# A change to a kernel

A Trainium2 kernel in raw Bass. Each change is traced through the code before it is run; then its result is given, and at the end why.

## The inputs

From the reference program:

~~~python
D_MODEL = 1024
BATCH = 1
SEQ = 512
DEPTH = 2
GRID_W = 64
Q_BLOCK = 128
ROPE_THETA = 10000.0
EPS = 1e-6
GQA_HEADS = 8
GQA_KV_HEADS = 2
GQA_GROUP = GQA_HEADS // GQA_KV_HEADS
GQA_HEAD_DIM = 64
GQA_WIDTH = GQA_HEADS * GQA_HEAD_DIM
GQA_KV_WIDTH = GQA_KV_HEADS * GQA_HEAD_DIM
MLA_HEADS = 8
MLA_Q_RANK = 256
MLA_KV_RANK = 128
MLA_NOPE_DIM = 64
MLA_ROPE_DIM = 32
MLA_V_DIM = 64
MLA_QK_DIM = MLA_NOPE_DIM + MLA_ROPE_DIM
MLA_WIDTH = MLA_HEADS * MLA_V_DIM
MIX_WIDTH = GQA_WIDTH + MLA_WIDTH
IN_SIZES = (GQA_WIDTH, GQA_KV_WIDTH, GQA_KV_WIDTH, MLA_Q_RANK, MLA_KV_RANK + MLA_ROPE_DIM)
IN_WIDTH = sum(IN_SIZES)
IN_OFFSETS = tuple(int(v) for v in np.cumsum(IN_SIZES)[:-1])
MEM_TOKENS = 256
MEM_HEADS = 4
MEM_HEAD_DIM = 128
MEM_WIDTH = MEM_HEADS * MEM_HEAD_DIM
N_EXPERTS = 16
EXPERT_FF = 512
EC_CAPACITY_FACTOR = 2
CTX_LEN = 256
N_GROUPS = 4
GROUP_W = D_MODEL // N_GROUPS
HEAD_DIM = 64
N_HEADS = GROUP_W // HEAD_DIM
NA_WIN_ROWS = 8
NA_WIN_COLS = 16
def setup_inputs(seed=0):
    out = dict(first_inputs(seed))
    for name, value in second_inputs(seed + 1).items():
        if name != "x":
            out[name + "_2"] = value
    return out
def setup_inputs(seed=0):
    import zlib
    import numpy as np
    out = dict(_drawn_inputs(seed))
    spreads = {}
    factors = {'gqa_q_norm': 3.982,
     'gqa_k_norm': 3.686,
     'mla_q_norm': 3.524,
     'out_norm_gqa': 2.927,
     'out_norm_mla': 3.155,
     'ln_mem': 8.0,
     'ln_mem_kv': 8.0,
     'ln_ffn': 3.695,
     'ln_final': 2.809,
     'norm1_g_2': 7.996,
     'norm2_g_2': 4.569,
     'na_rpb_2': 41.251,
     'sgu_ln_g_2': 8.0,
     'sgu_ln_b_2': 8.0,
     'sgu_b_2': 8.0,
     'diff_lq1_2': 8.0,
     'diff_lk1_2': 8.0,
     'diff_lq2_2': 8.0,
     'diff_lk2_2': 8.0,
     'diff_subln_g_2': 64.0,
     'final_g_2': 9.061}
    for name, (base, spread) in spreads.items():
        noise = np.random.default_rng([zlib.crc32(name.encode()), seed]).standard_normal(out[name].shape)
        drawn = base * np.exp(spread * noise) if base else spread * noise
        out[name] = __import__('jax').numpy.asarray(drawn.astype(out[name].dtype))
    for name, factor in factors.items():
        out[name] = (out[name] * factor).astype(out[name].dtype)
    return out
~~~

## The kernel

This version passes the check below. Parts that the changes do not touch are left out, as marked.

~~~python
import math
from contextlib import ExitStack
import numpy as np
import concourse.bass as bass
from concourse import mybir
from concourse.alu_op_type import AluOpType as ALU
F32 = mybir.dt.float32
F32R = mybir.dt.float32r
ACT = mybir.ActivationFunctionType
AX = mybir.AxisListType.X
ADD, MUL, SUB, MAX = ALU.add, ALU.mult, ALU.subtract, ALU.max
P = 128
D = 1024
KD = D // P
T = 512
TB = T // P
CT = 256
L = 2
# ... lines 19 to 22 left out
EXPERTS, CAP, FF = 16, 64, 512
# ... lines 24 to 31 left out
TURN, VALUES = 3, 5
# ... lines 33 to 114 left out
    slots = np.tile(np.arange(CAP, dtype=f), (P, 1))
# ... lines 116 to 143 left out
BLOCKS = {}
# ... lines 145 to 151 left out
    lead, (rows, cols) = a.shape[:-2], a.shape[-2:]
    parts = []
# ... lines 154 to 159 left out
ENGINES = ("tensor_step", "vector_step", "scalar_step", "pool_step")
class Steps:
    def __init__(self, known, sems):
        self.known, self.sems, self.at = known, sems, {}
    def put(self, key, value):
        assert key not in self.at, key
        self.at[key] = value
    def after(self, key):
        sem, value = self.known[key] if self.known is not None else ("tensor_step", 1)
        return self.sems[sem], value
class Done:
    def __init__(self, steps, name):
        self.steps, self.name, self.count = steps, name, 0
    def __call__(self, *keys):
        self.count += 1
        for key in keys:
            self.steps.put(key, (self.name, self.count))
        return self.steps.sems[self.name], 1
    def meet(self, name):
# ... lines 179 to 182 left out
        return [(self.steps.sems[o], value) for o, value in others if value > 0]
class Ring:
    def __init__(self, steps, name, slots):
        self.steps, self.name, self.slots, self.n, self.owner, self.former = steps, name, slots, 0, {}, None
    def take(self, key):
        slot = self.n % len(self.slots)
        self.n += 1
        self.former = self.free(self.owner[slot]) if slot in self.owner else None
# ... lines 191 to 199 stand in the diff
    ctx = ExitStack()
    with ctx:
        def sem(name):
            return ctx.enter_context(nc.semaphore(name))
        tensor_step, vector_step, scalar_step, pool_step = (sem(n) for n in ENGINES)
        sems = dict(zip(ENGINES, (tensor_step, vector_step, scalar_step, pool_step)))
        st = Steps(known, sems)
        after = st.after
# ... lines 208 to 215 left out
        def sb(name, n, dtype=F32, stack=ctx):
            return stack.enter_context(nc.sbuf_tensor(name, [P, n], dtype))
# ... lines 218 to 220 left out
        X = sb("x", KD * T)[:, :].rearrange("p (k t) -> p k t", k=KD)
# ... lines 222 to 225 left out
        def rounded(name, at, n):
            with ExitStack() as place:
                if at:
                    sb(f"below_{name}", at, stack=place)
# ... lines 230 to 236 stand in the diff
        def v1(name, l=None, k=0, rows=P):
            c = V1[name if l is None else (name, l)] + k
            return vec1[0:rows, c:c + 1]
        class Carve:
# ... lines 241 to 253 left out
            def rounded(self, name, *dims):
                at = self.at
                self(*dims)
# ... lines 257 to 264 stand in the diff
            chunks.append((key, src, dims))
        def packed(key, name, lead, i, *dims):
            at, n = BLOCKS[name][i]
# ... lines 268 to 351 left out
        for n, key in enumerate(load_order):
# ... lines 353 to 362 left out
            if is_ff(key):
                splits += 1
                if splits > 2:
                    for z in range(2):
# ... lines 367 to 377 stand in the diff
        def turned(S, u):
            return S["PT"][u[4]] if isinstance(S["PT"], list) else S["PT"]
# ... lines 380 to 411 left out
        LAM = [c(8) for _ in range(L)]
# ... lines 413 to 415 left out
        for l in range(L):
            c = Carve(base2)
            H = c(KD, T + CT)
# ... lines 419 to 428 left out
            b = dict(H=H, YG=Y2, **{n: c.rounded(f"na_{n}{l}", 2, T + CT) for n in ("QH", "QL", "KH", "KL")}, V=c(6, 256),
                     MASK=com["AC"].slots[0], ZERO=com["AC"].slots[1][:, 0:1], BM=Ring(st, "BM" + t, com["SQ"].slots), **com)
            b.update(paired(c, t, T + CT, 4, (2, 2), [com["N"]]))
# ... lines 432 to 440 stand in the diff
            c = Carve(base2 + 2 * KD * (T + CT))
            b.update(H=c(KD, T + CT), **common(c, f".ff{l}", 2, 2))
# ... lines 443 to 448 left out
        def units(kind, l, pairs, blocks, heads=2):
            return [(kind, l, j, q, h) for j in pairs for q in range(blocks) for h in range(heads)]
# ... lines 451 to 453 left out
            return [pu + (h,) for h in range(1 if pu[0] == "x" else 2)]
        NG = 4 * TB
# ... lines 456 to 463 stand in the diff
            sems[name] = sem(name)
            st.put(key, (name, 16))
            return sems[name]
        small = {key: small_sem(key) for key in [("mats",), ("vec1",), ("vec2",), ("ctx",)]
# ... lines 468 to 479 left out
        def _(eng):
# ... lines 481 to 506 left out
            def tile(key, lhs, rhs, n=T, rows=P, free=(), ring=PB, needs=()):
                o = ring.take(key)[0:rows, 0:n]
                if ring.former:
                    eng.wait_ge(*after(ring.former))
                for k, (a, b) in enumerate(zip(lhs, rhs)):
                    if needs:
                        eng.wait_ge(*after(needs[k]))
                    i = mm(o, a, b, k == 0, k == len(lhs) - 1)
                i.then_inc(*done(("out", key), *free))
            def norm_sum(tag, S, k, nk, ones, n=T, ring=PO):
# ... lines 517 to 533 left out
                i.then_inc(*done(S["SQ"].free((tag, k)), *((("out", ("ms", tag)),) if k == nk - 1 else ())))
            def norm_sums(tag, S, ks, nk, ones, n=T, ring=PO):
                for k in ks:
# ... lines 537 to 551 stand in the diff
                    if PO.former:
# ... lines 553 to 559 stand in the diff
                for c in range(blocks):
                    for h, u in enumerate(us):
                        i = mm(o[rows * h:rows * h + rows, q * P:(q + 1) * P], V(u, c), turned(S, u).get(u)[:, c, :], c == 0, c == blocks - 1)
                i.then_inc(*done(*[turned(S, u).free(u) for u in us], *((("out", okey),) if last else ())))
# ... lines 564 to 568 left out
            def shares(okey, S, nq, heads):
                eng.wait_ge(*after(("rs", okey)))
                o = take_bank(("rb", okey))
                r = S["RS"].get(okey)
                rows = P // heads
                for q in range(nq):
                    for h in range(heads):
                        i = mm(o[rows * h:rows * h + rows, q * P:(q + 1) * P], r[:, q * heads + h:q * heads + h + 1].broadcast_to([P, rows]), mat("ident"))
                i.then_inc(*done(("out", ("rb", okey)), S["RS"].free(okey)))
            def attend_blocks(pus, S, score, V, blocks, okey, nq, between=None, turn_lag=1, value_lag=2):
                for i in range(len(pus) + value_lag):
# ... lines 580 to 586 left out
                    if value_lag <= i:
                        pu = pus[i - value_lag]
                        us = heads_of(pu)
                        last = pu[3] == nq(pu) - 1
# ... lines 591 to 609 stand in the diff
                if l == 0:
# ... lines 611 to 678 left out
                        tile(("S", u), [S["QM"].get((l, h))[0:QK, q * P:q * P + P]], [S["KM"].get((l, h))[0:QK, :]],
                             free=(S["QM"].free((l, h)), S["KM"].free((l, h))) if q == TB - 1 else ())
# ... lines 681 to 720 left out
                H = S["H"]
# ... lines 722 to 730 left out
                    tile(("S", pu + (0,)), [S["QT"][:, j, q * P:q * P + P]], [S["KT"][:, j, :]], n=CT)
# ... lines 732 to 744 left out
                H = S["H"]
# ... lines 746 to 890 left out
            for l in range(L):
                S = B["four", l]
                H = S["H"]
# ... lines 894 to 988 left out
                def beside(g):
                    return lambda i: out_proj(g, range(2 * i - 2, 2 * i)) if 1 <= i <= KD // 2 else None
# ... lines 991 to 1007 left out
                S = B["df", l]
# ... lines 1009 to 1041 stand in the diff
                S = B["ff", l]
                parts = (("", slice(0, T), T, "n2x"), ("c", slice(T, T + CT), CT, "n2c"))[:1 + both]
# ... lines 1044 to 1079 left out
        def _(eng):
# ... lines 1081 to 1087 left out
            def squares(tag, S, srcs, n=T, needs=None):
                for k, a in enumerate(srcs):
                    if needs:
                        eng.wait_ge(*after(needs(k)))
                    r, key = (S["AC"], tag) if k == 0 and summed_first(tag) else (S["SQ"], (tag, k))
                    s = r.take(key)
                    if r.former:
                        eng.wait_ge(*after(r.former))
                    act(s[:, 0:n], a, ACT.Square).then_inc(*done(("sq", tag, k)))
# ... lines 1097 to 1105 left out
            def copy(dst, key, src, *keys, ring=PB, **k):
                eng.wait_ge(*after(("out", key)))
                act(dst, src, **k).then_inc(*done(ring.free(key), *keys))
            def keys_down(u, S, blocks):
                ring = turned(S, u)
                pt = ring.take(u)
                if ring.former:
                    eng.wait_ge(*after(ring.former))
                for part in range(0, blocks, 4):
                    n = min(4, blocks - part)
                    key = ("T", u, part)
                    eng.wait_ge(*after(("out", key)))
                    act(pt[:, part:part + n, :], PB.get(key)[:, 0:n * P].rearrange("p (c q) -> p c q", c=n)).then_inc(*done(PB.free(key), ("pt", u, part)))
# ... lines 1119 to 1133 left out
            def shares(okey, S, nq):
                b = S["RB"].take(okey)
                if S["RB"].former:
                    eng.wait_ge(*after(S["RB"].former))
                copy(b[:, 0:nq * P], ("rb", okey), PB.get(("rb", okey))[:, 0:nq * P], ("rbc", okey))
            def attend_blocks(pus, S, one, blocks, okey, nq, between=None, turn_lag=1, value_lag=2):
                for i in range(len(pus) + value_lag):
                    if between:
                        between(i)
                    if turn_lag <= i < len(pus) + turn_lag and len(heads_of(pus[i - turn_lag])) == 2:
                        keys_down(heads_of(pus[i - turn_lag])[0], S, blocks(pus[i - turn_lag]))
                    if i < len(pus):
# ... lines 1146 to 1159 stand in the diff
                S = B["mix", l]
                H, tag = S["H"], ("mix", l)
# ... lines 1162 to 1164 left out
                def high(t):
                    eng.wait_ge(*after(("rope", l, t)))
                    act(S["H5R"][:, t, :], S["TA"].get(("g", l, t))).then_inc(*done(("high5", l, t)))
# ... lines 1168 to 1229 left out
                H = S["H"]
# ... lines 1231 to 1317 left out
            for l in range(L):
                both = l == 0
                S = B["four", l]
                H = S["H"]
# ... lines 1322 to 1396 left out
                def na_exps(pu):
# ... lines 1398 to 1402 left out
                    for u in heads_of(pu):
                        eng.wait_ge(*after(("nb", u)))
                        p, at = S["PR"].get(u), 2 * pu[3] + u[4]
                        src = p if pu[0] == "n" else PB.get(("Sc", u))[:, 0:CT]
                        act(p if pu[0] == "n" else p[:, 0:CT], src, ACT.Exp, bias=S["ST"].get(u)[:, 0:1], scale=-1.0,
                            accum_out=r[:, at:at + 1]).then_inc(*done(*((PB.free(("Sc", u)),) if pu[0] == "nc" else ()), S["ST"].free(u), ("e", u)))
                attend_blocks(na_blocks(l), S, na_exps, lambda pu: 6 if pu[0] == "n" else 2, okey, lambda pu: TB if pu[0] == "n" else 2)
                for other in meet(("df", l)):
                    eng.wait_ge(*other)
# ... lines 1412 to 1467 stand in the diff
                S = B["ff", l]
                def high(n):
                    kind, s, i = order[n]
# ... lines 1471 to 1475 left out
                    act(a, weights[slot_of[key]][:, :]).then_inc(*done(("high", key)))
# ... lines 1477 to 1515 left out
        def _(eng):
# ... lines 1517 to 1537 left out
            def apply(tag, S, src, dst, gains, names, n=T, ring=PO, frees=()):
                y = rstd(tag, S, ring, n)
                for k in range(len(src)):
                    keys = names(k) + ((S["Y"].free(tag),) if k == len(src) - 1 else ()) + (tuple(frees[k]) if frees else ())
                    stt(dst[k], src[k], gains(k), y, MUL, MUL).then_inc(*done(*keys))
# ... lines 1543 to 1548 left out
                    eng.tensor_reduce(s[:, 0:1], PB.get(("S", u))[:, 0:n], AX, MAX, negate=True).then_inc(*done(("nb", u)))
            def keys_down(u, S, blocks):
                ring = turned(S, u)
                pt = ring.take(u)
                if ring.former:
                    eng.wait_ge(*after(ring.former))
                for part in range(0, blocks, 4):
                    n = min(4, blocks - part)
                    key = ("T", u, part)
                    eng.wait_ge(*after(("out", key)))
                    eng.tensor_copy(pt[:, part:part + n, :], PB.get(key)[:, 0:n * P].rearrange("p (c q) -> p c q", c=n)).then_inc(*done(PB.free(key), ("pt", u, part)))
# ... lines 1560 to 1566 stand in the diff
                eng.wait_ge(*after(("rbc", okey)))
                tt(dst, PO.get(okey)[:, 0:w], S["RB"].get(okey)[:, 0:w], MUL).then_inc(*done(PO.free(okey), S["RB"].free(okey), key))
                eng.wait_ge(vector_step, done.count)
            def attend_blocks(pus, S, first, blocks, okey, nq, dst, between=None, turn_lag=1, value_lag=2):
                for i in range(len(pus) + value_lag + 1):
# ... lines 1572 to 1579 left out
                    if turn_lag <= i < len(pus) + turn_lag:
                        pu = pus[i - turn_lag]
# ... lines 1582 to 1612 stand in the diff
                for other in meet(tag):
# ... lines 1614 to 1648 left out
                R, E, K = slice(64, 96), slice(96, 128), S["KR"]
# ... lines 1650 to 1685 left out
                H = S["H"]
# ... lines 1687 to 1693 left out
                H = S["H"]
# ... lines 1695 to 1714 left out
                E = slice(0, EXPERTS)
# ... lines 1716 to 1831 left out
            for l in range(L):
# ... lines 1833 to 1923 left out
                def na_tops(pu):
                    for u in heads_of(pu):
# ... lines 1926 to 1933 left out
                            eng.tensor_reduce(s[:, 0:1], PB.get(("Sc", u))[:, 0:CT], AX, ALU.min).then_inc(*done(("nb", u)))
# ... lines 1935 to 1937 left out
                        eng.tensor_tensor_reduce(p[:, 0:T], PB.get(("S", u)), S["BM"].get(u), 1.0, 3.0e38, ADD, ALU.min,
                                                 s[:, 0:1]).then_inc(*done(PB.free(("S", u)), S["BM"].free(u)))
                        eng.wait_ge(vector_step, done.count)
                        eng.wait_ge(*after(("out", ("Sc", u))))
                        eng.tensor_tensor_reduce(p[:, T:T + CT], PB.get(("Sc", u))[:, 0:CT], S["ZERO"].broadcast_to([P, CT]), 1.0, s[:, 0:1], ADD, ALU.min,
                                                 s[:, 0:1]).then_inc(*done(PB.free(("Sc", u)), ("nb", u)))
                def beside(g):
                    return lambda i: add_out(g, range(2 * i - 2, 2 * i)) if 1 <= i <= KD // 2 else None
                attend_blocks(na_blocks(l), S, na_tops, lambda pu: 6 if pu[0] == "n" else 2, okey, lambda pu: TB if pu[0] == "n" else 2,
                              lambda pu: (S["YG"][:, pu[2], 0:T], ("y2", l, 1, pu[2], 0)) if pu[0] == "n" else (S["YG"][:, pu[2], T:T + CT], ("y2", l, 1, pu[2], 1)),
                              beside(2))
                for other in meet(("df", l)):
# ... lines 1950 to 2014 stand in the diff
                S = B["ff", l]
                def low(n):
                    kind, s, i = order[n]
# ... lines 2018 to 2021 left out
                    eng.wait_ge(*after(("high", key)))
# ... lines 2023 to 2053 left out
        def _(eng):
# ... lines 2055 to 2063 left out
                eng.tensor_tensor(a, S[ring].get(rkey)[0:rows, :], tab_c[0:rows, :], MUL).then_inc(*done(("ta", rkey)))
# ... lines 2065 to 2072 left out
                        eng.tensor_tensor(a, a, S["SQ"].get((tag, k))[:, 0:n], ADD).then_inc(*done(S["SQ"].free((tag, k)), *((("summed", tag),) if k == KD - 2 else ())))
# ... lines 2074 to 2085 left out
                    eng.tensor_tensor(q, q, S["TAB"][64:96, 2, :], MUL).then_inc(*done(("qc", l, h)))
# ... lines 2087 to 2103 left out
            for l in range(L):
# ... lines 2105 to 2128 left out
                for n in range(len(us)):
                    if n + 1 < len(us):
                        fetch(n + 1)
                    eng.wait_ge(*after(("bl", us[n])))
                    b = S["BM"].get(us[n])
                    eng.tensor_tensor(b, S["MASK"], b, SUB).then_inc(*done(("bm", us[n])))
                    eng.wait_ge(pool_step, done.count)
                for other in meet(("df", l)):
# ... lines 2137 to 2144 stand in the diff
                        cosine(("dqr", l, n, j), (l, n, j), S, S["TAB"][:, 0, :])
                add_squares(S, [(("n2x", l), T), (("n2c", l), CT)][:2 - l])
# ... lines 2147 to 2154 left out
    one = np.zeros((P, N1), f)
    two = np.zeros((P, N2), f)
    def put(dst, at, a):
        dst[:, at:at + a.shape[1]] = a
# ... lines 2159 to 2200 left out
    _, steps = program(None)
# ... lines 2202 to 2205 left out
~~~

## The check

Each version is built for the chip and then run in the instruction-level simulator with its race detector on. The run must end, and the outputs must be finite and agree with the reference within bounds. A version can fail by a data race, a semaphore race, a deadlock, NaN or inf, wrong values, a read of memory that it has not written, or a refusal by the build. The simulator fills memory that was never written with NaN and refuses most reads of bytes that still belong to an earlier tile. The race detector takes semaphore waits and drains, with what follows from them, as order. Queue order serves between TensorE's matmuls and transposes, except in the row-tile case below; on another engine it does not order a compute instruction's write after an earlier compute instruction's read, whatever the distance. It also counts as data races, when nothing orders them, two engines on one PSUM bank and 32-partition quadrant, reads included; two matmuls from different row tiles of one tiling mode into one bank and quadrant; and two Pool instructions in which different Q7 cores both read or both write the same 16 partitions, the cores being counted from each operand's start partition. A wait on an engine's compute instruction covers its earlier compute instructions. Most reads of SBUF or PSUM bytes last written under another tensor's name are refused, padding included.

## Change 1, to the kernel above

~~~diff
--- before.py
+++ after.py
@@ -191,9 +191,20 @@
         self.owner[slot] = key
         self.steps.put(("slot", self.name, key), slot)
         return self.slots[slot]
+    def take_pair(self, key):
+        self.n += self.n % 2
+        slot = self.n % len(self.slots)
+        self.n += 2
+        formers = [self.free(self.owner[i]) for i in (slot, slot + 1) if i in self.owner]
+        self.owner[slot] = self.owner[slot + 1] = key
+        self.steps.put(("slot", self.name, key), slot)
+        return self.pairs[slot // 2], formers
     def get(self, key):
         known = self.steps.known
         return self.slots[0 if known is None else known[("slot", self.name, key)]]
+    def get_pair(self, key):
+        known = self.steps.known
+        return self.pairs[0 if known is None else known[("slot", self.name, key)] // 2]
     def free(self, key):
         return ("free", self.name, key)
 def build(nc, A, known):
@@ -230,7 +241,8 @@
                 return sb(name, n, F32R, stack=place)
         HH, HL, *HIDS = [rounded(name, KEPT + i * KD * (T + CT), KD * (T + CT))[:, :].rearrange("p (k t) -> p k t", k=KD)
                          for i, name in enumerate(("tokens_high", "tokens_low", "hidden_0", "hidden_1"))]
-        banks = [ctx.enter_context(nc.psum_tensor(f"bank_{i}", [P, 512], F32)) for i in range(8)]
+        pairs = [ctx.enter_context(nc.psum_tensor(f"banks_{i}", [P, 1024], F32)) for i in range(4)]
+        banks = [pairs[i // 2][:, 512 * (i % 2):512 * (i % 2) + 512] for i in range(8)]
         def mat(name, k=P, m=P):
             i = MATS.index(name) * P
             return mats[0:k, i:i + m]
@@ -257,8 +269,9 @@
                 return self.shaped(rounded(name, at, self.at - at)[:, :], dims)
             def ring(self, name, n, *dims):
                 return Ring(st, name, [self(*dims) for _ in range(n)])
-        PB = Ring(st, "PB", [b[:, :] for b in banks[0:6]])
-        PO = Ring(st, "PO", [b[:, :] for b in banks[6:8]])
+        PB = Ring(st, "PB", banks[0:6])
+        PB.pairs = [p[:, :] for p in pairs[0:3]]
+        PO = Ring(st, "PO", banks[6:8])
         W = Ring(st, "W", [w[:, :] for w in weights])
         chunks = []
         def chunk(key, src, *dims):
@@ -367,11 +380,9 @@
                         holder[4 + 2 * ((splits - 1) % 2) + z] = SPLIT[key[1]].free(key)
         used = []
         def common(c, tag, sq=3, sums=1):
-            return dict(SQ=c.ring("SQ" + tag, sq, T), Y=c.ring("Y" + tag, 2, T), N=c(T), AC=c.ring("AC" + tag, sums, T))
+            parts = dict(SQ=c.ring("SQ" + tag, sq, T), Y=c.ring("Y" + tag, 2, T), N=c(T), SUMS=c(sums, T))
+            return dict(parts, AC=Ring(st, "AC" + tag, [parts["SUMS"][:, i, :] for i in range(sums)]))
         summed_first = lambda tag: tag[0] in ("mem", "moe", "fin1", "fin2", "n2x", "n2c") or tag in (("mix", 1), ("n1x", 1), ("n1c", 1))
-        def attention(c, tag, nk, p_slots, t_slots):
-            return dict(PR=c.ring("PR" + tag, p_slots, nk), PT=c.ring("PT" + tag, t_slots, nk // P, P),
-                        ST=c.ring("ST" + tag, 6, 16))
         def paired(c, tag, nk, p_slots, t_slots, spread=None):
             return dict(RB=Ring(st, "RB" + tag, spread) if spread else c.ring("RB" + tag, 1, T), RS=c.ring("RS" + tag, 3, 8), PR=c.ring("PR" + tag, p_slots, nk),
                         PT=[c.ring(f"PT{h}" + tag, n, nk // P, P) for h, n in enumerate(t_slots)], ST=c.ring("ST" + tag, 6, 1))
@@ -432,9 +443,10 @@
             B["na", l] = b
             c = Carve(base3)
             t = f".df{l}"
-            b = dict(H=H, YG=Y2, Q=c(T + CT), KZ=c(4, T + CT), V=c(6, 256), TAB=c(2, T),
-                     QR=c.ring("QR" + t, 1, T), TA=c.ring("TA" + t, 1, T), TBB=c(T), **com)
-            b.update(attention(c, t, T + CT, 4, 4))
+            b = dict(H=H, YG=Y2, **{n: c.rounded(f"df_{n}{l}", 2, T + CT) for n in ("QH", "QL", "KH", "KL")}, V=c(6, 256), TAB=com["SUMS"],
+                     QR=Ring(st, "QR" + t, com["SQ"].slots), TA=c.ring("TA" + t, 1, T), TBB=c(T), **com)
+            b.update(RB=c.ring("RB" + t, 1, T), RS=c.ring("RS" + t, 3, 8), PR=c.ring("PR" + t, 4, T + CT),
+                     PT=c.ring("PT" + t, 3, 6, P), ST=c.ring("ST" + t, 6, 8))
             B["df", l] = b
             c = Carve(base2 + 4 * KD * (T + CT))
             b = dict(HH=HH, HL=HL, HID=Ring(st, f"HID{l}", HIDS), RT=c.ring(f"RT{l}", 2, T + CT))
@@ -456,8 +468,13 @@
         PREP_AT = [NG - 4, NG - 2] + [NG + 4 * j + 2 * h for j in range(3) for h in range(2)]
         def na_blocks(l):
             return blocks_of("n", l, range(2), TB) + (blocks_of("nc", l, range(2), 2) if l == 0 else [])
-        def df_units(l, j):
-            return units("d", l, [j], TB) + (units("dc", l, [j], 2) if l == 0 else [])
+        def df_units(l):
+            return [u for j in range(2) for u in units("d", l, [j], TB) + (units("dc", l, [j], 2) if l == 0 else [])]
+        DF_LAG, DF_POST = 2, (5, 6, 7, 8)
+        def df_ends(u):
+            return u[4] == 1 and u[3] == (TB if u[0] == "d" else 2) - 1
+        def df_okey(u):
+            return ("o" + u[0], u[1], u[2])
         block = ctx.enter_context(nc.Block())
         def small_sem(key):
             name = "load_" + "_".join(str(x) for x in key)
@@ -537,15 +554,23 @@
                     norm_sum(tag, S, k, nk, ones, n, ring)
             def turn(u, S, blocks, ready="p"):
                 eng.wait_ge(*after((ready, u)))
-                pk = (u, 0) if u[0] in ("d", "dc") else u
-                p = S["PR"].get(pk)
+                p = S["PR"].get(u)
                 for part in range(0, blocks, 4):
                     o = PB.take(("T", u, part))
                     if PB.former:
                         eng.wait_ge(*after(PB.former))
                     for c in range(part, min(part + 4, blocks)):
                         i = tr(o[:, (c - part) * P:(c - part + 1) * P], p[:, c * P:(c + 1) * P])
-                    i.then_inc(*done(("out", ("T", u, part)), *((S["PR"].free(pk),) if part + 4 >= blocks else ())))
+                    i.then_inc(*done(("out", ("T", u, part)), *((S["PR"].free(u),) if part + 4 >= blocks else ())))
+            def turn_wide(u, S, blocks):
+                eng.wait_ge(*after(("p", u)))
+                p = S["PR"].get((u, 0))
+                o, formers = PB.take_pair(("T", u))
+                for former in formers:
+                    eng.wait_ge(*after(former))
+                for c in range(blocks):
+                    i = tr(o[:, c * P:(c + 1) * P], p[:, c * P:(c + 1) * P])
+                i.then_inc(*done(("out", ("T", u)), S["PR"].free((u, 0))))
             def values(us, S, V, blocks, okey, first, last, q):
                 if first:
                     PO.take(okey)
@@ -553,7 +578,7 @@
                         eng.wait_ge(*after(PO.former))
                 o = PO.get(okey)
                 for u in us:
-                    for part in range(0, blocks, 4):
+                    for part in range(0, blocks, 4) if u[0] not in ("d", "dc") else (0,):
                         eng.wait_ge(*after(("pt", u, part)))
                 n = len(us)
                 rows = P // n
@@ -591,19 +616,6 @@
                         values(us, S, V, blocks(us[0]), okey(pu), pu[3] == 0, last, pu[3])
                         if last:
                             shares(okey(pu), S, nq(pu), len(us))
-            def attend(us, S, score, V, blocks, okey, nq, between=None, turn_lag=TURN, value_lag=VALUES):
-                for i in range(len(us) + value_lag):
-                    if between:
-                        between(i)
-                    if i < len(us):
-                        score(us[i])
-                    if turn_lag <= i < len(us) + turn_lag:
-                        turn(us[i - turn_lag], S, blocks(us[i - turn_lag]))
-                    if value_lag <= i:
-                        u = us[i - value_lag]
-                        heads = 1 if u[0] == "x" else 2
-                        if u[4] == heads - 1:
-                            values(us[i - value_lag - heads + 1:i - value_lag + 1], S, V, blocks(u), okey(u), u[3] == 0, u[3] == nq(u) - 1, u[3])
             for l in range(L):
                 S = B["mix", l]
                 H, tag = S["H"], ("mix", l)
@@ -1009,33 +1021,61 @@
                 project_rows("dv", "w_dv", 6)
                 wdq = weight(("w_dq", l))
                 wdk = weight(("w_dk", l))
-                def df_score(u):
+                def df_score(u, half):
                     kind, _, j, q, h = u
-                    for half in range(2):
-                        z = S["KZ"][:, 2 * h + half, :]
+                    for n in ("dq", "dk"):
+                        for key in [(n + "l", l, j, i) for i in range(2) if kind == "d" or i]:
+                            if both or n == "dk" or key[3] == 0:
+                                eng.wait_ge(*after(key))
+                    o, formers = PB.take_pair(("S", u, half))
+                    for former in formers:
+                        eng.wait_ge(*after(former))
+                    z = 2 * h + half
+                    r = slice(32 * z, 32 * z + 32)
+                    at = q * P + (0 if kind == "d" else T)
+                    for n, (a, b) in enumerate((("QH", "KH"), ("QH", "KL"), ("QL", "KH"))):
+                        lhs = S[a][r, j, at:at + P]
                         if kind == "d":
-                            lhs = [S["Q"][:, q * P:q * P + P]]
-                            tile(("S", u, half), lhs, [z[:, 0:T]])
-                            tile(("Sc", u, half), lhs, [z[:, T:T + CT]], n=CT)
-                        else:
-                            tile(("Sc", u, half), [S["Q"][:, T + q * P:T + q * P + P]], [z[:, T:T + CT]], n=CT)
-                for j in range(2):
-                    project("dq", "w_dq", [j], both, True, wdq)
-                    project("dk", "w_dk", [j], True, True, wdk)
-                    for n in ("dq", "dk"):
-                        eng.wait_ge(*after(("dqr", l, n, j)))
-                        tile(("drot", l, n, j), [mat("rot_diff")], [S["QR"].get((l, n, j))])
-                    for key in [("dqc", l, j, i) for i in range(1 + both)]:
-                        eng.wait_ge(*after(key))
-                    for key in [("dkc", l, j, i) for i in range(2)]:
-                        eng.wait_ge(*after(key))
-                    attend(df_units(l, j), S, df_score,
-                           lambda u, c: S["V"][:, c + (TB if u[0] == "dc" else 0), 64 * (2 * u[2] + u[4]):64 * (2 * u[2] + u[4]) + 64],
-                           lambda u: 6 if u[0] == "d" else 2, lambda u: ("o" + u[0], l, u[2]), lambda u: TB if u[0] == "d" else 2,
-                           beside(1) if j == 0 else None, 2, 3)
+                            mm(o[:, 0:T], lhs, S[b][r, j, 0:T], n == 0, n == 2)
+                        c = T if kind == "d" else 0
+                        i = mm(o[:, c:c + CT], lhs, S[b][r, j, T:T + CT], n == 0, n == 2)
+                    i.then_inc(*done(("out", ("S", u, half))))
+                def df_turn(n, j):
+                    eng.wait_ge(*after(("dqr", l, n, j)))
+                    tile(("drot", l, n, j), [mat("rot_diff")], [S["QR"].get((l, n, j))])
+                def df_norm(j):
                     norm_sums(("od", l, j), S, range(1), 1, "head64", ring=PB)
                     if both:
                         norm_sums(("odc", l, j), S, range(1), 1, "head64", CT, PB)
+                project("dq", "w_dq", [0], both, True, wdq)
+                project("dk", "w_dk", [0], True, True, wdk)
+                df_turn("dq", 0)
+                project("dq", "w_dq", [1], both, True, wdq)
+                df_turn("dk", 0)
+                project("dk", "w_dk", [1], True, True, wdk)
+                df_turn("dq", 1)
+                us = df_units(l)
+                for i in range(len(us) + DF_LAG + 1):
+                    if i == 0:
+                        df_turn("dk", 1)
+                    beside(1)(i)
+                    if i == len(us) // 2 + DF_POST[1]:
+                        df_norm(0)
+                    if i < len(us):
+                        df_score(us[i], 0)
+                    if DF_LAG <= i < len(us) + DF_LAG:
+                        u = us[i - DF_LAG]
+                        turn_wide(u, S, 6 if u[0] == "d" else 2)
+                    if i < len(us):
+                        df_score(us[i], 1)
+                    if DF_LAG < i and us[i - DF_LAG - 1][4] == 1:
+                        u = us[i - DF_LAG - 1]
+                        values([u[:4] + (h,) for h in range(2)], S,
+                               lambda u, c: S["V"][:, c + (TB if u[0] == "dc" else 0), 64 * (2 * u[2] + u[4]):64 * (2 * u[2] + u[4]) + 64],
+                               6 if u[0] == "d" else 2, df_okey(u), u[3] == 0, df_ends(u), u[3])
+                        if df_ends(u):
+                            shares(df_okey(u), S, u[3] + 1, 2)
+                df_norm(1)
                 out_proj(3)
                 norm_pairs(2, l, S, range(KD - 2, KD))
                 meet(("ff", l))
@@ -1146,14 +1186,6 @@
                         one(pus[i])
                     if value_lag <= i and pus[i - value_lag][3] == nq(pus[i - value_lag]) - 1:
                         shares(okey(pus[i - value_lag]), S, nq(pus[i - value_lag]))
-            def attend(us, S, one, blocks, between=None, turn_lag=TURN):
-                for i in range(len(us) + turn_lag):
-                    if between:
-                        between(i)
-                    if i >= turn_lag:
-                        keys_down(us[i - turn_lag], S, blocks(us[i - turn_lag]))
-                    if i < len(us):
-                        one(us[i])
             exp_set()
             squares(("mix", 0), B["mix", 0], [X[:, k, :] for k in range(KD)], needs=lambda k: ("xin", k // 2))
             for l in range(L):
@@ -1412,56 +1444,72 @@
                 S = B["df", l]
                 for c in range(6):
                     copy(S["V"][:, c, :], ("dv", l, c), PB.get(("dv", l, c))[:, 0:256], ("dvc", l, c))
-                eng.wait_ge(*after(("dz", l)))
-                def df_one(u):
-                    kind = u[0]
-                    eng.wait_ge(*after(("nb", u)))
-                    s = S["ST"].get(u)
-                    for half in range(2):
-                        p = S["PR"].take((u, half))
-                        if S["PR"].former:
-                            eng.wait_ge(*after(S["PR"].former))
-                        b = s[:, 4 + half:5 + half]
-                        if kind == "d":
-                            act(p[:, 0:T], PB.get(("S", u, half)), ACT.Exp, bias=b, scale=32 ** -0.5, accum_out=s[:, 6 + 2 * half:7 + 2 * half]).then_inc(*done(PB.free(("S", u, half))))
-                            act(p[:, T:T + CT], PB.get(("Sc", u, half))[:, 0:CT], ACT.Exp, bias=b, scale=32 ** -0.5, accum_out=s[:, 7 + 2 * half:8 + 2 * half]).then_inc(*done(PB.free(("Sc", u, half)), *((("e", u),) if half else ())))
-                        else:
-                            act(p[:, 0:CT], PB.get(("Sc", u, half))[:, 0:CT], ACT.Exp, bias=b, scale=32 ** -0.5, accum_out=s[:, 6 + half:7 + half]).then_inc(*done(PB.free(("Sc", u, half)), *((("e", u),) if half else ())))
-                for j in range(2):
-                    if both:
-                        if j:
-                            eng.wait_ge(*after(("out", ("odc", l, 0))))
-                        r = S["QR"].take((l, "dq", j))
-                        if S["QR"].former:
-                            eng.wait_ge(*after(S["QR"].former))
-                        copy(r, ("dq", l, j), PB.get(("dq", l, j)), ("dqr", l, "dq", j))
-                        copy(S["Q"][:, T:T + CT], ("dq", l, j, "c"), PB.get(("dq", l, j, "c"))[:, 0:CT], ("dqc", l, j, 1))
-                    else:
-                        r = S["QR"].take((l, "dq", j))
-                        if S["QR"].former:
-                            eng.wait_ge(*after(S["QR"].former))
-                        copy(r, ("dq", l, j), PB.get(("dq", l, j)), ("dqr", l, "dq", j))
-                    r = S["QR"].take((l, "dk", j))
+                def df_raw(n, j):
+                    r = S["QR"].take((l, n, j))
                     if S["QR"].former:
                         eng.wait_ge(*after(S["QR"].former))
-                    copy(r, ("dk", l, j), PB.get(("dk", l, j)), ("dqr", l, "dk", j))
-                    key = ("dk", l, j, "c")
-                    eng.wait_ge(*after(("out", key)))
-                    if j:
-                        eng.wait_ge(*after(("out", ("od", l, 0))))
-                        if both:
-                            eng.wait_ge(*after(("out", ("odc", l, 0))))
-                    for z in range(4):
-                        act(S["KZ"][32 * z:32 * z + 32, z, T:T + CT], PB.get(key)[32 * z:32 * z + 32, 0:CT]).then_inc(*done(*((PB.free(key), ("dkc", l, j, 1)) if z == 3 else ())))
-                        eng.wait_ge(scalar_step, done.count)
-                    attend(df_units(l, j), S, df_one, lambda u: 6 if u[0] == "d" else 2, None, 2)
-                    eng.wait_ge(*after(("out", ("od", l, j))))
-                    squares(("od", l, j), S, [PO.get(("od", l, j))])
+                    scale = 32 ** -0.5 if n == "dq" else 1.0
+                    copy(r, (n, l, j), PB.get((n, l, j)), ("dqr", l, n, j), scale=scale)
+                    if both or n == "dk":
+                        key = (n, l, j, "c")
+                        eng.wait_ge(*after(("out", key)))
+                        act(S["QH" if n == "dq" else "KH"][:, j, T:T + CT], PB.get(key)[:, 0:CT], scale=scale).then_inc(*done((n + "h", l, j, 1)))
+                def df_high(n, j):
+                    eng.wait_ge(*after(("drope", l, n, j)))
+                    act(S["QH" if n == "dq" else "KH"][:, j, 0:T], S["TA"].get((l, n, j))).then_inc(*done((n + "h", l, j, 0)))
+                def df_exp(u, half):
+                    n = T + CT if u[0] == "d" else CT
+                    if u[3] == u[4] == half == 0:
+                        S["RS"].take(df_okey(u))
+                        if S["RS"].former:
+                            eng.wait_ge(*after(S["RS"].former))
+                    eng.wait_ge(*after(("nb", u, half)))
+                    p = S["PR"].take((u, half))
+                    if S["PR"].former:
+                        eng.wait_ge(*after(S["PR"].former))
+                    s = S["ST"].get(u)
+                    at = 2 * u[3] + u[4]
+                    total = s[:, 2:3] if half else S["RS"].get(df_okey(u))[:, at:at + 1]
+                    act(p[:, 0:n], PB.get_pair(("S", u, half))[:, 0:n], ACT.Exp, bias=s[:, half:half + 1],
+                        accum_out=total).then_inc(*done(PB.free(("S", u, half)), ("e", u, half)))
+                def df_down(u):
+                    n = 6 if u[0] == "d" else 2
+                    pt = S["PT"].take(u)
+                    if S["PT"].former:
+                        eng.wait_ge(*after(S["PT"].former))
+                    eng.wait_ge(*after(("out", ("T", u))))
+                    act(pt[:, 0:n, :], PB.get_pair(("T", u))[:, 0:n * P].rearrange("p (c q) -> p c q", c=n)).then_inc(*done(PB.free(("T", u)), ("pt", u, 0)))
+                def df_squares(j):
+                    for i in range(1 + both):
+                        cols = (slice(0, T), slice(T, T + CT))[i]
+                        squares((("od", "odc")[i], l, j), S, [S["YG"][:, j, cols]], (T, CT)[i], lambda k: ("od2", l, j, i))
+                def df_roots(j):
                     root(("od", l, j), S, PB)
                     if both:
-                        eng.wait_ge(*after(("out", ("odc", l, j))))
-                        squares(("odc", l, j), S, [PO.get(("odc", l, j))[:, 0:CT]], CT)
                         root(("odc", l, j), S, PB, CT)
+                tiles4 = [(n, j) for j in range(2) for n in ("dq", "dk")]
+                for t in range(5):
+                    if t < 4:
+                        df_raw(*tiles4[t])
+                    if 1 <= t:
+                        df_high(*tiles4[t - 1])
+                us = df_units(l)
+                for i in range(len(us) + DF_LAG + 1):
+                    if i == len(us) // 2 + DF_POST[0]:
+                        df_squares(0)
+                    if i == len(us) // 2 + DF_POST[2]:
+                        df_roots(0)
+                    if i < len(us):
+                        df_exp(us[i], 0)
+                    if DF_LAG <= i < len(us) + DF_LAG:
+                        df_down(us[i - DF_LAG])
+                    if i < len(us):
+                        df_exp(us[i], 1)
+                    if DF_LAG < i and df_ends(us[i - DF_LAG - 1]):
+                        u = us[i - DF_LAG - 1]
+                        shares(df_okey(u), S, u[3] + 1)
+                df_squares(1)
+                df_roots(1)
                 mod_squares(2, l, S, both)
                 for other in meet(("ff", l)):
                     eng.wait_ge(*other)
@@ -1560,7 +1608,7 @@
             def shares(okey, S, us):
                 for u in us:
                     eng.wait_ge(*after(("e", u)))
-                r = S["RS"].get(okey)[:, 0:len(us)]
+                r = S["RS"].get(okey)
                 eng.reciprocal(r, r).then_inc(*done(("rs", okey)))
             def out_scaled(okey, S, w, dst, key):
                 eng.wait_ge(*after(("out", okey)))
@@ -1582,31 +1630,9 @@
                         if pu[3] == nq(pu) - 1:
                             shares(okey(pu), S, [u for q in range(nq(pu)) for u in heads_of(pu[:3] + (q,))])
                         keys_down(heads_of(pu)[-1], S, blocks(pu))
-            def share(u, S, n):
-                s = S["ST"].get(u)
-                eng.wait_ge(*after(("e", u)))
-                eng.reciprocal(s[:, 3:4], s[:, 2:3]).then_inc(*done())
-                eng.wait_ge(vector_step, done.count)
-                p = S["PR"].get(u)[:, 0:n]
-                ts(p, p, s[:, 3:4], None, MUL).then_inc(*done(("p", u), S["ST"].free(u)))
-            def attend(us, S, first, second, between=None, lag=1):
-                for i in range(len(us) + lag):
-                    if between:
-                        between(i)
-                    if i < len(us):
-                        first(us[i])
-                    if i >= lag:
-                        second(us[i - lag])
             def add_x(stage, m, key):
                 eng.wait_ge(*after(("out", key)))
                 tt(X[:, m, :], X[:, m, :], PB.get(key), ADD).then_inc(*done(PB.free(key), ("x", stage, m)))
-            def rope(key, rkey, S, tab_s, dst, rows=P, keys=(), ring="QR"):
-                eng.wait_ge(*after(("out", key)))
-                tt(S["TBB"][0:rows, :], PB.get(key)[0:rows, :], tab_s[0:rows, :], MUL).then_inc(*done(PB.free(key)))
-                eng.wait_ge(vector_step, done.count)
-                eng.wait_ge(*after(("ta", rkey)))
-                tt(dst, S["TA"].get(rkey)[0:rows, :], S["TBB"][0:rows, :], ADD).then_inc(*done(S["TA"].free(rkey), S[ring].free(rkey), *keys))
-                eng.wait_ge(vector_step, done.count)
             for l in range(L):
                 S = B["mix", l]
                 H, tag = S["H"], ("mix", l)
@@ -1950,65 +1976,70 @@
                     eng.wait_ge(*other)
                 S = B["df", l]
                 eng.wait_ge(*after(("tab2", l)))
-                eng.wait_ge(*after(("dz", l)))
-                def df_top(u):
-                    kind = u[0]
-                    s = S["ST"].take(u)
-                    if S["ST"].former:
-                        eng.wait_ge(*after(S["ST"].former))
-                    for half in range(2):
-                        if kind == "d":
-                            eng.wait_ge(*after(("out", ("S", u, half))))
-                            eng.tensor_reduce(s[:, 2 * half:2 * half + 1], PB.get(("S", u, half)), AX, MAX).then_inc(*done())
-                        eng.wait_ge(*after(("out", ("Sc", u, half))))
-                        at = 2 * half + 1 if kind == "d" else half
-                        eng.tensor_reduce(s[:, at:at + 1], PB.get(("Sc", u, half))[:, 0:CT], AX, MAX).then_inc(*done())
-                    eng.wait_ge(vector_step, done.count)
-                    if kind == "d":
-                        eng.tensor_reduce(s[:, 10:12], s[:, 0:4].rearrange("p (a b) -> p a b", a=2), AX, MAX).then_inc(*done())
-                        eng.wait_ge(vector_step, done.count)
-                        ts(s[:, 4:6], s[:, 10:12], -(32 ** -0.5), None, MUL).then_inc(*done(("nb", u)))
-                    else:
-                        ts(s[:, 4:6], s[:, 0:2], -(32 ** -0.5), None, MUL).then_inc(*done(("nb", u)))
-                def df_share(u):
-                    kind = u[0]
-                    n = T + CT if kind == "d" else CT
-                    s = S["ST"].get(u)
-                    eng.wait_ge(*after(("e", u)))
-                    if kind == "d":
-                        eng.tensor_reduce(s[:, 12:14], s[:, 6:10].rearrange("p (a b) -> p a b", a=2), AX, ADD).then_inc(*done())
-                        eng.wait_ge(vector_step, done.count)
-                        eng.reciprocal(s[:, 14:16], s[:, 12:14]).then_inc(*done())
-                        eng.wait_ge(vector_step, done.count)
-                    else:
-                        eng.reciprocal(s[:, 14:16], s[:, 6:8]).then_inc(*done())
-                        eng.wait_ge(vector_step, done.count)
-                    tt(s[:, 15:16], s[:, 15:16], LAM[l][:, 4:5], MUL).then_inc(*done())
-                    eng.wait_ge(vector_step, done.count)
-                    p, q = S["PR"].get((u, 0))[:, 0:n], S["PR"].get((u, 1))[:, 0:n]
-                    ts(p, p, s[:, 14:15], None, MUL).then_inc(*done())
-                    eng.wait_ge(vector_step, done.count)
-                    stt(p, q, s[:, 15:16], p, MUL, ADD).then_inc(*done(("p", u), S["ST"].free(u), S["PR"].free((u, 1))))
-                for j in range(2):
-                    if j:
-                        eng.wait_ge(*after(("out", ("od", l, 0))))
-                    rope(("drot", l, "dq", j), (l, "dq", j), S, S["TAB"][:, 1, :], S["Q"][:, 0:T], keys=(("dqc", l, j, 0),))
-                    key, rkey = ("drot", l, "dk", j), (l, "dk", j)
+                tiles4 = [(n, j) for j in range(2) for n in ("dq", "dk")]
+                def df_rope(n, j):
+                    key, a = ("drot", l, n, j), S["TA"].get((l, n, j))
                     eng.wait_ge(*after(("out", key)))
                     tt(S["TBB"], PB.get(key), S["TAB"][:, 1, :], MUL).then_inc(*done(PB.free(key)))
                     eng.wait_ge(vector_step, done.count)
-                    eng.wait_ge(*after(("ta", rkey)))
-                    for z in range(4):
-                        r = slice(32 * z, 32 * z + 32)
-                        tt(S["KZ"][r, z, 0:T], S["TA"].get(rkey)[r, :], S["TBB"][r, :], ADD).then_inc(*done(*((S["TA"].free(rkey), S["QR"].free(rkey), ("dkc", l, j, 0)) if z == 3 else ())))
-                        eng.wait_ge(vector_step, done.count)
-                    attend(df_units(l, j), S, df_top, df_share, beside(1) if j == 0 else None)
-                    def post(br, n, cols, i):
-                        apply((br, l, j), S, [PO.get((br, l, j))[:, 0:n]], [S["YG"][:, j, cols]], lambda k: LAM[l][:, 5:6],
-                              lambda k: (("y2", l, 3, j, i),), n=n, ring=PB, frees=[(PO.free((br, l, j)),)])
-                    post("od", T, slice(0, T), 0)
-                    if both:
-                        post("odc", CT, slice(T, T + CT), 1)
+                    eng.wait_ge(*after(("ta", (l, n, j))))
+                    tt(a, a, S["TBB"], ADD).then_inc(*done(("drope", l, n, j), S["QR"].free((l, n, j))))
+                    eng.wait_ge(vector_step, done.count)
+                def df_low(n, j):
+                    high, low = [S[("Q" if n == "dq" else "K") + x] for x in "HL"]
+                    if both or n == "dk":
+                        key = (n, l, j, "c")
+                        eng.wait_ge(*after((n + "h", l, j, 1)))
+                        stt(low[:, j, T:T + CT], PB.get(key)[:, 0:CT], 32 ** -0.5 if n == "dq" else 1.0, high[:, j, T:T + CT], MUL, SUB).then_inc(*done(PB.free(key), (n + "l", l, j, 1)))
+                    eng.wait_ge(*after((n + "h", l, j, 0)))
+                    tt(low[:, j, 0:T], S["TA"].get((l, n, j)), high[:, j, 0:T], SUB).then_inc(*done((n + "l", l, j, 0), S["TA"].free((l, n, j))))
+                def df_top(u, half):
+                    if half == 0:
+                        s = S["ST"].take(u)
+                        if S["ST"].former:
+                            eng.wait_ge(*after(S["ST"].former))
+                    s = S["ST"].get(u)
+                    key = ("S", u, half)
+                    eng.wait_ge(*after(("out", key)))
+                    eng.tensor_reduce(s[:, half:half + 1], PB.get_pair(key)[:, 0:T + CT if u[0] == "d" else CT], AX, MAX, negate=True).then_inc(*done(("nb", u, half)))
+                def df_join(u):
+                    n = T + CT if u[0] == "d" else CT
+                    s, at = S["ST"].get(u), 2 * u[3] + u[4]
+                    eng.wait_ge(*after(("e", u, 1)))
+                    eng.reciprocal(s[:, 3:4], s[:, 2:3]).then_inc(*done())
+                    eng.wait_ge(vector_step, done.count)
+                    stt(s[:, 4:5], s[:, 3:4], S["RS"].get(df_okey(u))[:, at:at + 1], LAM[l][:, 4:5], MUL, MUL).then_inc(*done())
+                    eng.wait_ge(vector_step, done.count)
+                    p, q = S["PR"].get((u, 0))[:, 0:n], S["PR"].get((u, 1))[:, 0:n]
+                    stt(p, q, s[:, 4:5], p, MUL, ADD).then_inc(*done(("p", u), S["ST"].free(u), S["PR"].free((u, 1))))
+                def df_post(j):
+                    for i in range(1 + both):
+                        y = S["YG"][:, j, (slice(0, T), slice(T, T + CT))[i]]
+                        apply((("od", "odc")[i], l, j), S, [y], [y], lambda k: LAM[l][:, 5:6], lambda k: (("y2", l, 3, j, i),), n=(T, CT)[i], ring=PB)
+                for n, j in tiles4:
+                    df_rope(n, j)
+                    df_low(n, j)
+                us = df_units(l)
+                for i in range(len(us) + DF_LAG + 2):
+                    beside(1)(i)
+                    if i < len(us):
+                        df_top(us[i], 0)
+                    if 1 <= i <= len(us):
+                        u = us[i - 1]
+                        df_join(u)
+                        if df_ends(u):
+                            shares(df_okey(u), S, [])
+                    if i < len(us):
+                        df_top(us[i], 1)
+                    if DF_LAG + 1 < i and df_ends(us[i - DF_LAG - 2]):
+                        u = us[i - DF_LAG - 2]
+                        c = int(u[0] == "dc")
+                        out_scaled(df_okey(u), S, (T, CT)[c], S["YG"][:, u[2], (slice(0, T), slice(T, T + CT))[c]], ("od2", l, u[2], c))
+                    if i == len(us) // 2 + DF_POST[3]:
+                        df_post(0)
+                if len(us) // 2 + DF_POST[3] >= len(us) + DF_LAG + 2:
+                    df_post(0)
+                df_post(1)
                 add_out(3)
                 for other in meet(("ff", l)):
                     eng.wait_ge(*other)
@@ -2137,8 +2168,6 @@
                     eng.wait_ge(*other)
                 S = B["df", l]
                 eng.dma_start(S["TAB"], A["k_tabs"].rearrange("p (a t) -> p a t", a=6)[:, 4:6, :]).then_inc(small[("tab2", l)], 16)
-                eng.memset(S["KZ"], 0.0).then_inc(*done(("dz", l)))
-                eng.wait_ge(pool_step, done.count)
                 eng.wait_ge(*after(("tab2", l)))
                 for j in range(2):
                     for n in ("dq", "dk"):
~~~

### Trace

**Step 1. Hunks, in order.**
- `Ring` gains `take_pair` and `get_pair`: the PB counter is rounded up to even, two slots get one owner.
- Banks become halves of four [P,1024] PSUM tensors. PB has six banks (three pairs), PO has two.
- `common` adds `SUMS`, with AC as views of it. `attention` is removed.
- df buffers: QH, QL, KH, KL rounded; TAB on SUMS; QR on the SQ slots; new RB, RS, PR, PT, ST.
- `df_units` covers both j. `DF_LAG, DF_POST = 2, (5, 6, 7, 8)`.
- TensorE: `turn_wide`; 32-row `df_score`; one unit loop with `df_norm(0)` in it.
- ScalarE: `df_raw`, `df_high`, `df_exp`, `df_down`, squares and roots at loop positions.
- VectorE: full-row reciprocal in `shares`; `df_top`, `df_join`, `df_post`.
- Pool: the KZ memset and its `dz` key go.

**Step 2. Pair geometry.** A "d" score writes `o[:, 0:T]`, 512 fp32, one bank, then `o[:, T:T + CT]` in the next bank. Each matmul stays in one bank, and each bank gets its own n == 0 start. `turn_wide` puts c=0..3 in the first bank and c=4,5 in the second. The Trainium skill's PSUM page limits one matmul output to a bank; this is kept.

**Step 3. Row tiles.** `r = slice(32 * z, 32 * z + 32)` uses row tile z=2h+half. Do two row tiles meet in one bank? All matmuls of one call share z, and reuse of a pair waits on `formers`, freed by `df_exp` after its read. Ordered by semaphore.

**Step 4. Operands before the first read.** TensorE waits on "dql"/"dkl"; `df_low` posts these after waiting on "dqh"/"dkh". So high and low are both in place. At l=1 the "dq" context key is skipped by `if both or n == "dk" or key[3] == 0`, matching writers that skip it. The waits on `dz` vanish from both ScalarE and VectorE along with the memset, so no key dangles.

**Step 5. QR on the SQ slots.** Can `df_squares` overwrite a live QR? QR is read by PE (`drot`), by Pool (`ta`) and not after `df_rope`, which waits on both. The squares wait on "od2", posted later by VectorE. That wait covers it.

**Step 6. Arithmetic.** Q is scaled by `32 ** -0.5`, high and low alike. `df_join` forms (1/sum2)·sum1·LAM, adds q times that to p, and `out_scaled` divides by sum1. This equals p/sum1 + LAM·q/sum2, as before.

**Step 7. `shares` reciprocal.** `r = S["RS"].get(okey)` is now 8 columns. For "odc", q=0..1 and h=0..1 write `at` 0..3 only, so columns 4..7 are read without a write in this phase; the "nc" units do likewise. Whether those arena bytes were written earlier, and under which name, depends on the omitted Carve and earlier phases. PE reads only the columns it needs. Open, possibly harmless.

**Step 8. Pair rotation in the loop, l=0.** `df_units(0)` has (8+4)·2 = 24 units. A trip of PE takes S(i,0), T(i-2), S(i,1): three pairs, so with pairs a, b, c each trip returns to a. First trips: at i=1, `beside(1)` takes single banks before S(1,0). The first two fill one pair, and S(1,1) comes back to that pair three takes later. VectorE runs its `beside(1)(i)` before its `df_top(us[i], ...)`, so those banks are freed in time. No cycle there.

**Step 9. The `rb` bank.** At i=10 unit 7 ends; PE takes ("rb", okey) after S(10,1). S(11,1) meets that pair again. ScalarE's `shares` at the end of its i=10 frees it through `copy`. VectorE posted "rs" at i=8. Also free of a cycle.

**Step 10. Trip with `df_norm(0)`.** PE does it at i = 12+`DF_POST[1]` = 18, before S(18,0). `norm_sums(..., ring=PB)` for "od" and "odc" uses two PB banks, read by `root(..., PB)` and `apply(..., ring=PB)`. Call their pair a (counter residues 0,1). Then:
- S(18,0): residues 2,3, pair b.
- T(16): residues 4,5, pair c.
- S(18,1): residues 0,1, pair a again, both owners being the norm sums.

`for former in formers: eng.wait_ge(*after(former))` therefore makes PE wait for the release of both norm banks. Who releases them? ScalarE's `df_roots(0)` stands at i = 12+`DF_POST[2]` = 19, and VectorE's `df_post(0)` at 12+8 = 20. The bodies of `root` and `rstd` are omitted, but no reader of these banks comes before ScalarE trip 19.

**Step 11. Can ScalarE reach trip 19?** Its trip 18 holds `df_exp(us[18], 1)`, which does `eng.wait_ge(*after(("nb", u, half)))`. VectorE posts that in `df_top(us[18], 1)` after waiting on ("out", ("S", u, 1)), which is PE's S(18,1). So: PE S(18,1) waits for the root, the root waits behind exp(18,1), exp waits for top(18,1), top waits for PE S(18,1). A closed cycle, independent of timing.

**Step 12. Is the starting parity an escape?** Before the norm the counter is even, since S(17,1) was a pair and no `rb` comes at i=17 (units end at 7, 11, 19, 23, so `rb` trips are 10, 14, 22, 26). Two singles fill exactly one pair. At l=1, 16 units, the norm comes at i=14 with one single; the next pair skips the odd slot, and S(14,1) still lands on the norm's slot while the root waits at i=15. The same cycle.

**Step 13. Last trips.** `df_norm(1)`, `df_squares(1)` and `df_roots(1)` stand after the loops, with no scores behind them. No further cycle there.

**Step 14. Weighing.** The cycle of steps 10 and 11 is met on every schedule, first at layer 0. The unwritten RS columns would come earlier, but whether they count rests on unseen lines. Forecast: the kernel deadlocks over the PB pair held by the head norm sums.

Verdict before the run: it deadlocks (chance of passing: 6 in 100).

### Result

The version deadlocked.

~~~text
DeadlockException: Deadlock detected!
simulate(): machine quiescent with 6 timeline(s) still parked — deadlock:
  Core 0: DVE waits for PE, PE waits for DVE.
  Core 0: DVE is stuck at I-22975 (TensorReduce, kernel.py:2004): tensor_step (Sem100) is 1266 and must be >= 1267. PE I-8936 (Matmult, kernel.py:521) would add 1, but comes 6 instructions after I-8930, where PE is stuck; 583 more instructions would add to it.
  Core 0: PE is stuck at I-8930 (EventSemaphore, just before kernel.py:521): vector_step (Sem101) is 1231 and must be >= 1245. DVE I-22975 (TensorReduce, kernel.py:2004) would add 1, but DVE is stuck at it; 726 more instructions would add to it.
  Core 0: ACT is stuck at I-18393 (EventSemaphore, just before kernel.py:1123): vector_step (Sem101) is 1231 and must be >= 1232. DVE I-22975 (TensorReduce, kernel.py:2004) would add 1, but DVE is stuck at it; 726 more instructions would add to it.
  Core 0: SP is stuck at I-599 (DMACopy, kernel.py:495): tensor_step (Sem100) is 1266 and must be >= 1309. PE I-8936 (Matmult, kernel.py:521) would add 1, but comes 6 instructions after I-8930, where PE is stuck; 583 more instructions would add to it.
  Core 0: PL is stuck at I-24957 (EventSemaphore, just before kernel.py:2104): scalar_step (Sem102) is 873 and must be >= 904. ACT I-18394 (Activation, kernel.py:1123) would add 1, but comes 1 instruction after I-18393, where ACT is stuck; 579 more instructions would add to it.
~~~

## Trying a fix

Steps 10 and 11 found this cycle. DVE's 1232, awaited by ACT, is `df_top(us[18], 1)`; PE's 1245 falls in `df_post(0)`, after two more trips. Root and post must precede the second score of the norm's trip; `DF_POST` alone can place both there, keeping the overlap.

~~~diff
--- before.py
+++ after.py
@@ -471,5 +471,5 @@
         def df_units(l):
             return [u for j in range(2) for u in units("d", l, [j], TB) + (units("dc", l, [j], 2) if l == 0 else [])]
-        DF_LAG, DF_POST = 2, (5, 6, 7, 8)
+        DF_LAG, DF_POST = 2, (5, 6, 6, 5)
         def df_ends(u):
             return u[4] == 1 and u[3] == (TB if u[0] == "d" else 2) - 1
~~~

At layer 0 ScalarE now roots before `df_exp(us[18], 0)`, and VectorE posts at the end of trip 17, before `df_top(us[18], 0)`. Both need only PE's norm at the start of trip 18, whose inputs come from trip 17 or earlier. Layer 1 does the same at trips 13 and 14. The remaining risk lies in later, unrun code, such as the full-width `reciprocal` in `shares`, whose unwritten columns the run has already passed once at layer 0. Chance of passing: 77 in 100.

The patched version passed the check.

The run confirms the cure in the simulator, at both layers; the patched version was not run on a chip. The bodies of `norm_sum`, `root` and `rstd` are left out, so that root and post need only the norm rests on those lines and on this run. The edit takes back none of the change and adds no wait. It gives up the trips of slack between norm, root and post: VectorE now stands at the end of trip 17 until ScalarE's root of trip 18. With these values, as with the former ones, `if len(us) // 2 + DF_POST[3] >= len(us) + DF_LAG + 2:` never holds and could go.

## Why change 1 failed

The deciding rule comes from the code: each engine runs its stream in order, and each caller of `take_pair` waits for both former owners, so a bank's release may not stand behind work that needs its next take. Before the change `norm_sums` stood after `attend`, with no score of that j behind it. A chip would hang too; the Trainium skill's hang page names unsatisfiable semaphore waits as a cause.

The trace in hindsight. Steps 10 and 11 decided it; the pair and the stuck unit are right. Step 11 goes by way of the root; the release that PE awaits is on `vector_step`, an increment inside `df_post(0)` at VectorE trip 20. The direct cycle is DVE and PE; ACT is blocked as a consequence.

Step 8, "S(1,1) comes back to that pair three takes later", does not hold at layer 1, where `beside(1)` takes two banks: with `DF_LAG` 2, trip 1 has no turn, so S(1,1) is two takes after and lands on the third pair. There the return begins at trip 2.

Steps 7, 8 and 10 leaned on left-out lines. The second suspicion, the 8-column reciprocal in `shares`, also stands in the patched version, so the check does not object to it. Step 7 is also too wide: the three-slot RS ring gives "odc" of j=1 the slot of "od" of j=0, whose eight columns were written in this phase, so of the two "odc" rows that of j=0 alone reads columns 4..7 that this phase did not write. Step 12's layer 1 cycle was not run: the failing version stopped at layer 0.

To carry over. When a bank of a shared ring stays taken while a software pipeline goes on taking, count the takes until the same slot returns, and check that every engine on which the release depends does its part before its own first instruction that depends on that next take.
